# Rework of the last output GEMM and of the closing layer norm for the second row tile

A Trainium2 kernel in Tile, reviewed for correctness before it was run.

## The reference

~~~python
import jax, jax.numpy as jnp
from jax import lax
import numpy as np
D_MODEL = 2048
BATCH = 1
SEQ = 256
DEPTH = 1
D_MIX = D_MODEL
D_POOL = D_MIX // 2
D_LRU = D_MIX - D_POOL
POOL_WINDOWS = (2, 4, 8, 16)
N_POOL_GROUPS = len(POOL_WINDOWS)
POOL_GROUP = D_POOL // N_POOL_GROUPS
N_LRU_HEADS = 8
LRU_HEAD = D_LRU // N_LRU_HEADS
CONV_WIDTH = 4
CONV_PAD = (1, 2)
RG_C = 8.0
D_FF = 4 * D_MODEL
LN_EPS = 1e-5
DEEPNORM_ALPHA = (2 * DEPTH) ** 0.25
DEEPNORM_BETA = (8 * DEPTH) ** -0.25
kernel_name = "hybrid_pool_rglru_deepnorm_encoder"
def layer_norm(x, g, b):
    xf = x.astype(jnp.float32)
    mu = jnp.mean(xf, axis=-1, keepdims=True)
    var = jnp.mean(jnp.square(xf - mu), axis=-1, keepdims=True)
    y = (xf - mu) * lax.rsqrt(var + LN_EPS) * g.astype(jnp.float32) + b.astype(jnp.float32)
    return y.astype(x.dtype)
def window_mean(u, w):
    S = u.shape[1]
    c = jnp.pad(jnp.cumsum(u.astype(jnp.float32), axis=1), ((0, 0), (1, 0), (0, 0)))
    t = jnp.arange(S)
    lo = jnp.clip(t - w // 2, 0, S)
    hi = jnp.clip(t + w // 2, 0, S)
    s = jnp.take(c, hi, axis=1) - jnp.take(c, lo, axis=1)
    cnt = (hi - lo).astype(jnp.float32)
    return s / cnt[None, :, None]
def multiscale_pool(u, w_pool, pool_scale):
    B, S, _ = u.shape
    ug = u.reshape(B, S, N_POOL_GROUPS, POOL_GROUP)
    means = jnp.stack([window_mean(ug[:, :, g], w) for g, w in enumerate(POOL_WINDOWS)], axis=2)
    d = (means - ug.astype(jnp.float32)).astype(u.dtype)
    out = jnp.einsum('bsgi,gio->bsgo', d, w_pool).reshape(B, S, D_POOL)
    return out * pool_scale
def depthwise_conv(u, conv_w, conv_b):
    y = lax.conv_general_dilated(u, conv_w, window_strides=(1,), padding=[CONV_PAD],
                                 dimension_numbers=('NWC', 'WIO', 'NWC'),
                                 feature_group_count=u.shape[-1])
    return y + conv_b
def _combine(c1, c2):
    a1, b1 = c1
    a2, b2 = c2
    return a1 * a2, a2 * b1 + b2
def linear_scan(a, b, reverse):
    return lax.associative_scan(_combine, (a, b), reverse=reverse, axis=1)[1]
def rg_lru_bidirectional(xc, w_a, b_a, w_i, b_i, lam):
    B, S, C = xc.shape
    xh = xc.reshape(B, S, N_LRU_HEADS, LRU_HEAD)
    pre_r = jnp.einsum('bshi,nhio->nbsho', xh, w_a).reshape(2, B, S, C)
    pre_i = jnp.einsum('bshi,nhio->nbsho', xh, w_i).reshape(2, B, S, C)
    r = jax.nn.sigmoid(pre_r.astype(jnp.float32) + b_a.astype(jnp.float32)[:, None, None, :])
    i = jax.nn.sigmoid(pre_i.astype(jnp.float32) + b_i.astype(jnp.float32)[:, None, None, :])
    log_a = -RG_C * r * jax.nn.softplus(-lam.astype(jnp.float32))[:, None, None, :]
    a = jnp.exp(log_a)
    mult = jnp.sqrt(-jnp.expm1(2.0 * log_a))
    b = mult * i * xc.astype(jnp.float32)[None]
    h_fwd = linear_scan(a[0], b[0], False)
    h_bwd = linear_scan(a[1], b[1], True)
    return (h_fwd + h_bwd).astype(xc.dtype)
def hybrid_mixer(x, w_in, w_pool, pool_scale, conv_w, conv_b,
                 w_rg_a, b_rg_a, w_rg_i, b_rg_i, rg_lambda, w_out):
    proj = jnp.einsum('bsd,de->bse', x, w_in)
    u_pool = proj[..., :D_POOL]
    u_rec = proj[..., D_POOL:D_POOL + D_LRU]
    u_gate = proj[..., D_POOL + D_LRU:]
    y_pool = multiscale_pool(u_pool, w_pool, pool_scale)
    xc = depthwise_conv(u_rec, conv_w, conv_b)
    h = rg_lru_bidirectional(xc, w_rg_a, b_rg_a, w_rg_i, b_rg_i, rg_lambda)
    y_rec = h * jax.nn.gelu(u_gate)
    y = jnp.concatenate([y_pool, y_rec], axis=-1)
    return jnp.einsum('bse,ed->bsd', y, w_out)
def squared_relu_mlp(x, w1, w2):
    h = jnp.square(jax.nn.relu(jnp.einsum('bsd,df->bsf', x, w1)))
    return jnp.einsum('bsf,fd->bsd', h, w2)
def setup_inputs(seed: int = 0) -> dict:
    key = jax.random.key(seed)
    ks = jax.random.split(key, 20)
    f32 = jnp.float32
    def nrm(k, shape, scale):
        return jax.random.normal(k, shape, f32) * scale
    x = jax.random.normal(ks[0], (BATCH, SEQ, D_MODEL), f32)
    ln_mix_g = 1.0 + nrm(ks[1], (DEPTH, D_MODEL), 0.02)
    ln_mix_b = nrm(ks[2], (DEPTH, D_MODEL), 0.02)
    w_in = nrm(ks[3], (DEPTH, D_MODEL, D_POOL + 2 * D_LRU), D_MODEL ** -0.5)
    w_pool = nrm(ks[4], (DEPTH, N_POOL_GROUPS, POOL_GROUP, POOL_GROUP), POOL_GROUP ** -0.5)
    pool_scale = 1.0 + nrm(ks[5], (DEPTH, D_POOL), 0.1)
    conv_w = nrm(ks[6], (DEPTH, CONV_WIDTH, 1, D_LRU), CONV_WIDTH ** -0.5)
    conv_b = nrm(ks[7], (DEPTH, D_LRU), 0.02)
    w_rg_a = nrm(ks[8], (DEPTH, 2, N_LRU_HEADS, LRU_HEAD, LRU_HEAD), LRU_HEAD ** -0.5)
    b_rg_a = nrm(ks[9], (DEPTH, 2, D_LRU), 0.02)
    w_rg_i = nrm(ks[10], (DEPTH, 2, N_LRU_HEADS, LRU_HEAD, LRU_HEAD), LRU_HEAD ** -0.5)
    b_rg_i = nrm(ks[11], (DEPTH, 2, D_LRU), 0.02)
    u = jax.random.uniform(ks[12], (DEPTH, 2, D_LRU), f32, minval=0.9, maxval=0.999)
    s = u ** (1.0 / RG_C)
    rg_lambda = jnp.log(s) - jnp.log1p(-s)
    w_out = nrm(ks[13], (DEPTH, D_MIX, D_MODEL), D_MIX ** -0.5 * DEEPNORM_BETA)
    ln_ffn_g = 1.0 + nrm(ks[14], (DEPTH, D_MODEL), 0.02)
    ln_ffn_b = nrm(ks[15], (DEPTH, D_MODEL), 0.02)
    w_mlp_in = nrm(ks[16], (DEPTH, D_MODEL, D_FF), D_MODEL ** -0.5 * DEEPNORM_BETA)
    w_mlp_out = nrm(ks[17], (DEPTH, D_FF, D_MODEL), D_FF ** -0.5 * DEEPNORM_BETA)
    return {"x": x, "ln_mix_g": ln_mix_g, "ln_mix_b": ln_mix_b, "w_in": w_in,
            "w_pool": w_pool, "pool_scale": pool_scale, "conv_w": conv_w, "conv_b": conv_b,
            "w_rg_a": w_rg_a, "b_rg_a": b_rg_a, "w_rg_i": w_rg_i, "b_rg_i": b_rg_i,
            "rg_lambda": rg_lambda, "w_out": w_out, "ln_ffn_g": ln_ffn_g, "ln_ffn_b": ln_ffn_b,
            "w_mlp_in": w_mlp_in, "w_mlp_out": w_mlp_out}
def reference(x, ln_mix_g, ln_mix_b, w_in, w_pool, pool_scale, conv_w, conv_b,
              w_rg_a, b_rg_a, w_rg_i, b_rg_i, rg_lambda, w_out, ln_ffn_g, ln_ffn_b,
              w_mlp_in, w_mlp_out):
    for l in range(DEPTH):
        mix = hybrid_mixer(x, w_in[l], w_pool[l], pool_scale[l], conv_w[l], conv_b[l],
                           w_rg_a[l], b_rg_a[l], w_rg_i[l], b_rg_i[l], rg_lambda[l], w_out[l])
        x = layer_norm(DEEPNORM_ALPHA * x + mix, ln_mix_g[l], ln_mix_b[l])
        ffn = squared_relu_mlp(x, w_mlp_in[l], w_mlp_out[l])
        x = layer_norm(DEEPNORM_ALPHA * x + ffn, ln_ffn_g[l], ln_ffn_b[l])
    return x
_drawn_inputs = setup_inputs
def setup_inputs(seed=0):
    import zlib
    import numpy as np
    out = dict(_drawn_inputs(seed))
    spreads = {}
    factors = {'ln_mix_g': 2.702,
     'ln_mix_b': 2.741,
     'b_rg_a': 64.0,
     'b_rg_i': 47.915,
     'ln_ffn_g': 7.729,
     'ln_ffn_b': 7.644}
    for name, (base, spread) in spreads.items():
        noise = np.random.default_rng([zlib.crc32(name.encode()), seed]).standard_normal(out[name].shape)
        drawn = base * np.exp(spread * noise) if base else spread * noise
        out[name] = __import__('jax').numpy.asarray(drawn.astype(out[name].dtype))
    for name, factor in factors.items():
        out[name] = (out[name] * factor).astype(out[name].dtype)
    return out
~~~

## The kernel before

This version passed the check below.

~~~python
from collections import deque
from contextlib import ExitStack
import concourse.bass as bass
import concourse.tile as tile
from concourse import mybir
from concourse.masks import make_identity
from concourse._compat import with_exitstack
F32 = mybir.dt.float32
F32R = mybir.dt.float32r
AF = mybir.ActivationFunctionType
ALU = mybir.AluOpType
P = 128
D = 2048
S = 256
KD = D // P
NT = S // P
ALPHA = 2.0 ** 0.25
EPS = 1e-5
PADL = 8
NCB = 7
LOOK = 4
HEAD = (("SP", 0, 256), ("ACT", 256, 256), ("SP", 512, 512), ("ACT", 1024, 1024))
LAG = 3
NKEEP = 8
HOLD = 7
CRA = 1.3
CRD = 2.0
NXB = 2
NWARM = 7
CUT1 = (0, 512, 1024, 1536, 2048)
CUT2 = (0, 256, 512, 768, 1024, 1344, 1664, 2048)
CUT3 = (0, 512, 1024, 1536, 2048)
LNE = {mybir.EngineType.DVE, mybir.EngineType.Activation}
NRAW = 4
@with_exitstack
def tile_encoder_block(ctx: ExitStack, tc: tile.TileContext, head_d, xT_d, x_d, w_in_d, w_rg_d, w_pool_d,
                       w_out_d, w1_d, w2_d, par_d, rcnt_d, gmix_d, bmix_d, gffn_d, bffn_d, out):
    nc = tc.nc
    ctx.enter_context(tc.manual_schedule(engines={mybir.EngineType.PE, mybir.EngineType.SP}))
    cst = ctx.enter_context(tc.tile_pool(name="cst", bufs=1))
    big = ctx.enter_context(tc.tile_pool(name="big", bufs=1))
    actp = ctx.enter_context(tc.tile_pool(name="actp", bufs=8))
    rawp = ctx.enter_context(tc.tile_pool(name="rawp", bufs=NRAW))
    wp = ctx.enter_context(tc.tile_pool(name="wp", bufs=NCB))
    psum = ctx.enter_context(tc.tile_pool(name="psum", bufs=8, space=bass.MemoryType.PSUM))
    seq = [0]
    def nm(base):
        seq[0] += 1
        return f"{base}_{seq[0]}"
    def ps_tile():
        return psum.tile([P, 512], F32, tag="ps", name=nm("ps"))
    def split(hi, lo, raw):
        nc.scalar.copy(out=hi, in_=raw)
        nc.vector.tensor_tensor(out=lo, in0=raw, in1=hi.bitcast(F32), op=ALU.subtract)
    class Slots:
        def __init__(self, pool, bufs):
            self.pool, self.bufs, self.used = pool, bufs, []
        def free(self):
            return len(self.used) < self.bufs or released[self.used[-self.bufs]]
    slots = [Slots(wp, NCB)]
    order, ready, released = [], [], []
    pos = [0]
    raws = [rawp]
    defer = [False]
    lows = []
    def put_lows():
        for hi, lo, raw in lows:
            nc.vector.tensor_tensor(out=lo, in0=raw, in1=hi.bitcast(F32), op=ALU.subtract)
        lows.clear()
    def pump(n):
        for _ in range(n):
            if len(ready) < len(order):
                emit_next()
    def emit_head(hi, lo):
        def part(a, w):
            return head_d[a * P:(a + w) * P].rearrange("(p c) -> p c", p=P)
        flat = land[:, :2048]
        for eng, a, w in HEAD:
            eng = {"SP": nc.sync, "ACT": nc.scalar}[eng]
            eng.dma_start(out=flat[:, a:a + w], in_=part(a, w))
        for k in range(4):
            c = slice(k * 256, k * 256 + 256)
            if k == 0:
                nc.vector.tensor_copy(out=hi[:, c], in_=head[:, k, 256:])
            split_x(k, head[:, k, :256].rearrange("p (t j) -> p t j", t=NT))
            if k == 0:
                nc.vector.tensor_tensor(out=lo[:, c], in0=head[:, k, 256:], in1=hi[:, c].bitcast(F32), op=ALU.subtract)
            else:
                split(hi[:, c], lo[:, c], head[:, k, 256:])
    def emit_next():
        i = len(ready)
        s = next((s for s in slots if s.free()), None)
        if s is None:
            return False
        s.used.append(i)
        rp_ = raws[i % len(raws)]
        hi = s.pool.tile([P, 1024], F32R, tag="whi", name=nm("whi"))
        lo = s.pool.tile([P, 1024], F32R, tag="wlo", name=nm("wlo"))
        if i == 0:
            with tc.manual_schedule(engines=LNE):
                emit_head(hi, lo)
            ready.append((hi, lo, i))
            released.append(False)
            return True
        raw = rp_.tile([P, 1024], F32, tag="raw", name=nm("raw"))
        src = source(order[i])
        w = src.shape[1]
        if i in (2, 4, 6):
            load_x(i // 2)
        nc.sync.dma_start(out=raw[:, :w], in_=src)
        if i in (2, 4, 6):
            split_x(slice(i * 2, i * 2 + 4), at_x(i // 2))
        if not defer[0]:
            split(hi[:, :w], lo[:, :w], raw[:, :w])
        else:
            nc.scalar.copy(out=hi, in_=raw)
            lows.append((hi, lo, raw))
        ready.append((hi, lo, i))
        released.append(False)
        return True
    def take(*key):
        while pos[0] in aside:
            pos[0] += 1
        i = pos[0]
        pos[0] += 1
        assert order[i] == key
        while len(ready) <= i:
            assert emit_next()
        while len(ready) < min(i + 1 + LOOK, len(order)) and emit_next():
            pass
        return ready[i]
    def give(w):
        released[w[2]] = True
    def ask(key):
        i = len(ready)
        order.insert(i, key)
        aside.add(i)
        emit_next()
        return i
    aside = set()
    lanes = [deque(), deque()]
    credit = [0.0, 0.0]
    clock = [0]
    def step(j):
        lane = lanes[j]
        if not lane:
            return False
        job = lane[0]
        if job[1] > clock[0] or (job[2] is not None and not job[2]()):
            return False
        got = next(job[0], None)
        if got is None:
            lane.popleft()
            return True
        a, d, lag, cond = (tuple(got) + (0, 0, 0, None)[len(got):])
        credit[0] -= a
        credit[1] -= d
        job[1], job[2] = clock[0] + lag, cond
        return True
    def side():
        clock[0] += 1
        credit[0] = min(credit[0] + CRA, 2 * CRA)
        credit[1] = min(credit[1] + CRD, 2 * CRD)
        while credit[0] > 0 and credit[1] > 0:
            if not any([step(j) for j in range(2)]):
                break
    def drain(cond):
        while not cond():
            if not any([step(j) for j in range(2)]):
                clock[0] += 1
    def start_job(j, gen):
        lanes[j].append([gen, 0, None])
    def source(key):
        kind, idx = key[0], key[1:]
        ap = {"in": w_in_d, "rg": w_rg_d, "pool": w_pool_d, "out": w_out_d, "w1": w1_d, "w2": w2_d}[kind]
        return ap[idx] if len(idx) > 1 else ap[idx[0]]
    def ord_in(p):
        order.extend(("in", p, kg) for kg in range(4))
    def ord_out(n, kgs):
        order.extend(("out", n, kg) for kg in kgs)
    lowk, highk = range(0, 4), range(4, 8)
    plan = [("pool", 1), ("pool", 2), ("rec", 1), ("pool", 3), ("rec", 2), ("gate", 0), ("rec", 3), ("gate", 1),
            ("out", 0), ("gate", 2), ("out", 1), ("gate", 3), ("out", 2), ("out", 3)]
    base = {"rec": 0, "pool": 4, "gate": 8}
    order.extend(("in", p, kg) for kg in range(4) for p in (0, 4))
    for kind, i in plan:
        if kind == "out":
            ord_out(i, lowk)
        else:
            ord_in(base[kind] + i)
    for n in range(4):
        ord_out(n, highk)
    for q in range(4):
        if q == 0:
            order.extend(("w1", p, kg) for kg in range(4) for p in range(2))
        order.extend(("w1", q * 8 + p, kg) for p in range(2 if q == 0 else 0, 8) for kg in range(4))
        order.extend(("w2", q, n, kg) for n in range(4) for kg in range(8))
    def mm(out_ap, lhsT, rhs, start=False, stop=False):
        nc.tensor.matmul(out_ap, lhsT=lhsT, rhs=rhs, start=start, stop=stop)
    xT = big.tile([P, KD, NT, 2, P], F32R, tag="xT", name="xT")
    z = big.tile([P, NT, D], F32, tag="z", name="z")
    land = z.rearrange("p t c -> p (t c)")
    head = land[:, :2048].rearrange("p (k c) -> p k c", k=4)
    def at_x(kg):
        a = {1: 2048, 2: 3072, 3: 0}[kg]
        return land[:, a:a + 1024].rearrange("p (k t j) -> p k t j", k=4, t=NT)
    def load_x(kg):
        nc.sync.dma_start(out=at_x(kg), in_=xT_d[kg - 1])
    def split_x(k, raw):
        split(xT[:, k, :, 0, :], xT[:, k, :, 1, :], raw)
    def ps_pair():
        return [ps_tile().rearrange("p (t h j) -> p t h j", t=NT, h=2) for _ in range(2)]
    def wide_some(ps, w, xs, kg, low, kks=range(4), stop=False):
        for kk in kks:
            k = kg * 4 + kk
            for n in range(2):
                c = slice(kk * 256 + n * P, kk * 256 + n * P + P)
                if low:
                    mm(ps[n][:, :, 1, :], w[1][:, c], xs[:, k, :, 0, :], stop=(stop and kk == 3))
                else:
                    mm(ps[n], w[0][:, c], xs[:, k], start=(k == 0), stop=(stop and kk == 3))
    def wide_mms(ps, w, xs, kg, piece=4, low_first=False):
        for k0 in range(0, 4, piece):
            for low in (low_first, not low_first):
                wide_some(ps, w, xs, kg, low, range(k0, k0 + piece), kg == 3 and low != low_first)
        give(w)
    def gemm_in(*pairs):
        pss = [ps_pair() for _ in pairs]
        for kg in range(4):
            for ps, pair in zip(pss, pairs):
                w = take("in", pair, kg)
                wide_mms(ps, w, xT, kg, 1 if w[2] == 0 else 4, len(pairs) == 1 and kg % 2 == 1)
                side()
        return pss
    def join(out, ps):
        for n in range(2):
            o = out[:, n].rearrange("p (t j) -> p t j", t=NT)
            nc.scalar.copy(out=o, in_=ps[n][:, :, 1, :])
            nc.vector.tensor_tensor(out=o, in0=ps[n][:, :, 0, :], in1=o, op=ALU.add)
    def act_mms(ps, a, kk, t, w, first, last, h=0):
        n = ps.shape[-1]
        c = slice(kk * 512 + h * n, kk * 512 + h * n + n)
        mm(ps, a[:, kk, t, 0], w[0][:, c], start=first)
        mm(ps, a[:, kk, t, 0], w[1][:, c])
        mm(ps, a[:, kk, t, 1], w[0][:, c], stop=last)
    yT = [None] * 8
    def gemm_out(key, acts, n, kgs, evac, hold=0, between=None, during=None):
        ps = [[ps_tile()] for _ in range(NT)]
        if hold:
            ps[1] = [p[:, :256] for p in (ps[1][0], ps_tile())]
        kgs = list(kgs)
        held = []
        def one(t, kg, w, part=None):
            for h, p in enumerate(ps[t]):
                if part is None or h == part:
                    for kk in range(2):
                        act_mms(p, acts[kg], kk, t, w, kg == kgs[0] and kk == 0, kg == kgs[-1] and kk == 1, h)
        for x, kg in enumerate(kgs):
            w = take(*key, n, kg)
            if key == ("out",):
                drain(lambda: yT[kg] is not None)
            one(0, kg, w)
            if x < len(kgs) - hold:
                one(1, kg, w)
                give(w)
            else:
                held.append((kg, w))
            if during is not None and x == 4:
                during()
            side()
        evac(0, n, ps[0][0])
        if between is not None:
            between()
        for h in range(len(ps[1])):
            for kg, w in held:
                one(1, kg, w, h)
                if h:
                    give(w)
            evac(1, n, ps[1][h], h)
    stats = [None] * NT
    def evac_add(scale, stat):
        def f(t, n, ps, h=0):
            w = ps.shape[-1]
            zs = z[:, t, n * 512 + h * w:n * 512 + h * w + w]
            if scale is None:
                nc.vector.tensor_tensor(out=zs, in0=zs, in1=ps, op=ALU.add)
            else:
                nc.vector.scalar_tensor_tensor(out=zs, in0=zs, scalar=scale, in1=ps, op0=ALU.mult, op1=ALU.add)
            if stat:
                nc.vector.bn_stats(out=stats[t][:, n + h], in_=zs)
        return f
    with ExitStack() as cA:
        hsp = cA.enter_context(tc.tile_pool(name="hsp", bufs=4))
        rp = cA.enter_context(tc.tile_pool(name="rp", bufs=1))
        sp2 = cA.enter_context(tc.tile_pool(name="sp2", bufs=2))
        par = cst.tile([P, 8, 12], F32, tag="par", name="par")
        rcnt = rp.tile([P, 4, S], F32, tag="rcnt", name="rcnt")
        def rec_in(pair, ps):
            u = sp2.tile([P, 2, S + 4], F32, tag="u", name=nm("u"))
            nc.gpsimd.memset(u[:, :, 0:1], 0.0)
            nc.gpsimd.memset(u[:, :, S + 1:S + 4], 0.0)
            join(u[:, :, 1:S + 1], ps)
            return u
        spl = {}
        def softplus():
            lam = par[:, :, 9:11]
            def small(n):
                return cst.tile([P, 8, 2], F32, tag=n, name=n)
            e, v, zz, z2, acc, sp4, sp8 = (small(n) for n in ("sp_e", "sp_v", "sp_z", "sp_z2", "sp_a", "sp4", "sp8"))
            tiny = cst.tile([P, 1], F32, tag="tiny", name="tiny")
            nc.vector.memset(tiny, 1e-34)
            spl.update(sp4=sp4, sp8=sp8, tiny=tiny)
            nc.vector.tensor_scalar(out=v, in0=lam, scalar1=-1.0, scalar2=None, op0=ALU.mult)
            nc.vector.tensor_tensor(out=v, in0=v, in1=lam, op=ALU.max)
            nc.scalar.activation(out=e, in_=v, func=AF.Exp, scale=-1.0)
            nc.vector.tensor_scalar(out=z2, in0=e, scalar1=2.0, scalar2=None, op0=ALU.add)
            nc.vector.reciprocal(out=z2, in_=z2)
            nc.vector.tensor_tensor(out=zz, in0=e, in1=z2, op=ALU.mult)
            nc.vector.tensor_tensor(out=z2, in0=zz, in1=zz, op=ALU.mult)
            yield 1.4, 1.0
            nc.vector.tensor_scalar(out=acc, in0=z2, scalar1=2.0 / 19, scalar2=2.0 / 17, op0=ALU.mult, op1=ALU.add)
            for d in (15, 13, 11, 9, 7, 5, 3, 1):
                nc.vector.tensor_tensor(out=acc, in0=acc, in1=z2, op=ALU.mult)
                nc.vector.tensor_scalar(out=acc, in0=acc, scalar1=2.0 / d, scalar2=None, op0=ALU.add)
                if d in (13, 9, 5):
                    yield 0, 0.8
            nc.vector.tensor_tensor(out=acc, in0=acc, in1=zz, op=ALU.mult)
            nc.vector.tensor_scalar(out=v, in0=lam, scalar1=-1.0, scalar2=0.0, op0=ALU.mult, op1=ALU.max)
            nc.vector.tensor_tensor(out=acc, in0=acc, in1=v, op=ALU.add)
            nc.vector.tensor_scalar(out=sp4, in0=acc, scalar1=4.0, scalar2=None, op0=ALU.mult)
            nc.vector.tensor_scalar(out=sp8, in0=acc, scalar1=-8.0, scalar2=None, op0=ALU.mult)
            yield 0, 0.8
        hs = [None] * 4
        def rec_job(pair, u):
            if pair == 0:
                yield from softplus()
            xc = sp2.tile([P, 2, S], F32, tag="xc", name=nm("xc"))
            for n in range(2):
                c = pair * 2 + n
                nc.scalar.activation(out=xc[:, n], in_=u[:, n, 0:S], func=AF.Identity, scale=par[:, c, 0:1],
                                     bias=par[:, c, 4:5])
                for j in range(1, 4):
                    nc.vector.scalar_tensor_tensor(out=xc[:, n], in0=u[:, n, j:j + S], scalar=par[:, c, j:j + 1],
                                                   in1=xc[:, n], op0=ALU.mult, op1=ALU.add)
                yield 0.4, 1.2
            xh = rp.tile([P, 2, 2, S], F32R, tag="xh", name=nm("xh"))
            split(xh[:, :, 0], xh[:, :, 1], xc)
            wi = ask(("rg", pair))
            yield 1.5, 1.7, LAG, lambda: len(ready) > wi
            whi, wlo = ready[wi][:2]
            r = rp.tile([P, 2, 2, S], F32, tag="r", name=nm("r"))
            i = rp.tile([P, 2, 2, S], F32, tag="i", name=nm("i"))
            t = rp.tile([P, 2, 2, S], F32, tag="t", name=nm("t"))
            e = rp.tile([P, 2, 2, S], F32, tag="e", name=nm("e"))
            for n in range(2):
                for m, dst in ((0, r), (1, i)):
                    ps = ps_tile().rearrange("p (d s) -> p d s", d=2)
                    for d in range(2):
                        o = (m * 4 + d * 2 + n) * P
                        mm(ps[:, d], whi[:, o:o + P], xh[:, n, 0], start=(d == 0))
                        mm(ps[:, d], whi[:, o:o + P], xh[:, n, 1])
                        mm(ps[:, d], wlo[:, o:o + P], xh[:, n, 0], stop=(d == 1))
                    for d in range(2):
                        nc.scalar.activation(out=dst[:, n, d], in_=ps[:, d], func=AF.Sigmoid,
                                             bias=par[:, pair * 2 + n, 5 + 2 * m + d:6 + 2 * m + d])
                if n == 1:
                    give(ready[wi])
                yield 1.45, 0
            nc.vector.tensor_tensor(out=i, in0=i, in1=xc[:, :, None, :].to_broadcast([P, 2, 2, S]), op=ALU.mult)
            nds = [(n, d) for n in range(2) for d in range(2)]
            for n, d in nds:
                nc.scalar.activation(out=t[:, n, d], in_=r[:, n, d], func=AF.Tanh,
                                     scale=spl["sp4"][:, pair * 2 + n, d:d + 1])
            yield 1.6, 1.13
            for n, d in nds:
                nc.scalar.activation(out=e[:, n, d], in_=r[:, n, d], func=AF.Exp,
                                     scale=spl["sp8"][:, pair * 2 + n, d:d + 1])
            yield 2.9, 0
            nc.vector.scalar_tensor_tensor(out=r, in0=e, scalar=1.0, in1=t, op0=ALU.add, op1=ALU.mult)
            nc.scalar.activation(out=t, in_=t, func=AF.Sqrt, bias=spl["tiny"])
            yield 2.3, 1.13
            nc.vector.tensor_scalar(out=r, in0=r, scalar1=-1.0, scalar2=1.0, op0=ALU.mult, op1=ALU.add)
            nc.vector.scalar_tensor_tensor(out=t, in0=e, scalar=1.0, in1=t, op0=ALU.add, op1=ALU.mult)
            yield 0, 1.7
            nc.vector.tensor_tensor(out=i, in0=i, in1=t, op=ALU.mult)
            yield 0, 1.13
            for n in range(2):
                nc.vector.tensor_tensor_scan(out=e[:, n, 0], data0=r[:, n, 0], data1=i[:, n, 0], initial=0.0,
                                             op0=ALU.mult, op1=ALU.add)
                nc.vector.tensor_tensor_scan(out=e[:, n, 1, ::-1], data0=r[:, n, 1, ::-1], data1=i[:, n, 1, ::-1],
                                             initial=0.0, op0=ALU.mult, op1=ALU.add)
                yield 0, 0.67
            h = hsp.tile([P, 2, S], F32, tag="hs", name=nm("hs"))
            nc.vector.tensor_tensor(out=h, in0=e[:, :, 0], in1=e[:, :, 1], op=ALU.add)
            hs[pair] = h
            yield 0, 0.6
        def act_tile():
            return actp.tile([P, 2, NT, 2, P], F32R, tag="act", name=nm("act"))
        def pool_in(g, ps):
            L = S + 2 * PADL
            u = sp2.tile([P, 2, L], F32, tag="pu", name=nm("pu"))
            nc.gpsimd.memset(u[:, :, 0:PADL], 0.0)
            nc.gpsimd.memset(u[:, :, PADL + S:L], 0.0)
            join(u[:, :, PADL:PADL + S], ps)
            return u
        def gate_in(ps):
            g = sp2.tile([P, 2, S + 2 * PADL], F32, tag="pu", name=nm("gu"))[:, :, :S]
            join(g, ps)
            return g
        def pool_job(g, u):
            cur = u
            lo_, hi_ = -PADL, S + PADL
            half = 1
            for st in range(g + 1):
                a = 1 if st == 0 else half // 2
                b = 0 if st == 0 else half // 2
                nlo, nhi = lo_ + a, hi_ - b
                nxt = rp.tile([P, 2, S + 2 * PADL], F32, tag=f"ps{st % 2}", name=nm("psum"))
                w = nhi - nlo
                o = nlo + PADL
                nc.vector.tensor_tensor(out=nxt[:, :, o:o + w], in0=cur[:, :, o - a:o - a + w],
                                        in1=cur[:, :, o + b:o + b + w], op=ALU.add)
                cur, lo_, hi_ = nxt, nlo, nhi
                half *= 2
                yield 0, 0.63
            d = rp.tile([P, 2, S], F32, tag="pd", name=nm("pd"))
            nc.vector.tensor_tensor(out=d, in0=cur[:, :, PADL:PADL + S],
                                    in1=rcnt[:, g, None, :].to_broadcast([P, 2, S]), op=ALU.mult)
            nc.vector.tensor_tensor(out=d, in0=d, in1=u[:, :, PADL:PADL + S], op=ALU.subtract)
            yield 0, 1.2
            dh = rp.tile([P, 2, 2, S], F32R, tag="dh", name=nm("dh"))
            split(dh[:, :, 0], dh[:, :, 1], d)
            wi = ask(("pool", g))
            yield 1.0, 1.2, LAG, lambda: len(ready) > wi
            whi, wlo = ready[wi][:2]
            ps = ps_tile().rearrange("p (o s) -> p o s", o=2)
            for o in range(2):
                for k in range(2):
                    b = k * 256 + o * P
                    mm(ps[:, o], whi[:, b:b + P], dh[:, k, 0], start=(o == 0 and k == 0))
                    mm(ps[:, o], whi[:, b:b + P], dh[:, k, 1])
                    mm(ps[:, o], wlo[:, b:b + P], dh[:, k, 0], stop=(o == 1 and k == 1))
            give(ready[wi])
            a = act_tile()
            yT[g] = a
            psv = ps.rearrange("p o (t j) -> p o t j", t=NT)
            for o in range(2):
                sc = par[:, g * 2 + o, 11:12]
                nc.scalar.activation(out=a[:, o, :, 0], in_=psv[:, o], func=AF.Copy, scale=sc)
                nc.vector.scalar_tensor_tensor(out=a[:, o, :, 1], in0=psv[:, o], scalar=sc,
                                               in1=a[:, o, :, 0].bitcast(F32), op0=ALU.mult, op1=ALU.subtract)
            yield 0.75, 0.8
        def gate_job(pair, g):
            yield 0, 0, 0, lambda: hs[pair] is not None
            nc.scalar.activation(out=g, in_=g, func=AF.Gelu_apprx_tanh)
            nc.vector.tensor_tensor(out=g, in0=g, in1=hs[pair], op=ALU.mult)
            yield 1.8, 0.6
            a = act_tile()
            split(a[:, :, :, 0], a[:, :, :, 1], g.rearrange("p n (t j) -> p n t j", t=NT))
            yT[4 + pair] = a
            yield 0.5, 0.6
        warm = cst.tile([P, P], mybir.dt.bfloat16, tag="warm", name="warm")
        nc.gpsimd.memset(warm, 0.0)
        wps = ps_tile()
        for _ in range(NWARM):
            mm(wps.rearrange("p (k j) -> p k j", k=4), warm, warm[:, None, :].to_broadcast([P, 4, P]), start=True, stop=True)
        ps_r, ps_p = gemm_in(0, 4)
        nc.sync.dma_start(out=par, in_=par_d)
        nc.sync.dma_start(out=rcnt, in_=rcnt_d.partition_broadcast(P))
        start_job(0, rec_job(0, rec_in(0, ps_r)))
        start_job(1, pool_job(0, pool_in(0, ps_p)))
        for kind, i in plan:
            if kind == "out":
                gemm_out(("out",), yT, i, lowk, evac_add(ALPHA, False))
                continue
            ps, = gemm_in(base[kind] + i)
            if kind == "rec":
                start_job(0, rec_job(i, rec_in(i, ps)))
            elif kind == "pool":
                start_job(1, pool_job(i, pool_in(i, ps)))
            else:
                start_job(1, gate_job(i, gate_in(ps)))
            if (kind, i) == ("pool", 3):
                nc.sync.dma_start(out=z, in_=x_d.rearrange("t p c -> p t c"))
        drain(lambda: not lanes[0] and not lanes[1])
    with ExitStack() as cB:
        gbp = cB.enter_context(tc.tile_pool(name="gbp", bufs=1))
        tp = cB.enter_context(tc.tile_pool(name="tp", bufs=2))
        ident = gbp.tile([P, P], F32, tag="ident", name="ident")
        make_identity(nc, ident)
        epst = gbp.tile([P, 1], F32, tag="eps", name="epst")
        nc.vector.memset(epst, EPS)
        dummy = gbp.tile([P, 1], F32, tag="dummy", name="dummy")
        def load_gb(g_d, b_d):
            gb = gbp.tile([P, 2, D], F32, tag="gb", name=nm("gb"))
            nc.sync.dma_start(out=gb[:, 0], in_=g_d.partition_broadcast(P))
            nc.sync.dma_start(out=gb[:, 1], in_=b_d.partition_broadcast(P))
            return gb
        def new_stats(*groups):
            for t in range(NT):
                stats[t] = gbp.tile([P, groups[t], 6], F32, tag=f"st{t}", name=nm("st"))
        def ln_apply(t, cuts, last=None, fill=0, cuts2=None, begun=None):
            mv = gbp.tile([P, 2], F32, tag=f"mv{t}", name=nm("mv"))
            v = gbp.tile([P, 4], F32, tag=f"lv{t}", name=nm("lv"))
            pieces = [slice(a, b) for a, b in zip(cuts, cuts[1:])]
            pieces2 = [slice(a, b) for a, b in zip(cuts2, cuts2[1:])] if cuts2 else pieces
            def first(c):
                nc.vector.scalar_tensor_tensor(out=z[:, t, c], in0=z[:, t, c], scalar=mv[:, 0:1], in1=gb[:, 0, c],
                                               op0=ALU.subtract, op1=ALU.mult)
            def second(c):
                nc.vector.scalar_tensor_tensor(out=z[:, t, c], in0=z[:, t, c], scalar=v[:, 3:4], in1=gb[:, 1, c],
                                               op0=ALU.mult, op1=ALU.add)
                if last is not None:
                    last(c)
            todo = deque(pieces)
            def some(n=1):
                while todo and n:
                    first(todo.popleft())
                    n -= 1
            nc.vector.bn_aggr(out=mv, in_=stats[t])
            nc.scalar.activation(out=v[:, 1:2], in_=mv[:, 1:2], func=AF.Sqrt, bias=epst)
            nc.vector.tensor_scalar(out=v[:, 0:1], in0=mv[:, 1:2], scalar1=EPS, scalar2=None, op0=ALU.add)
            some()
            if begun is not None:
                begun()
            nc.vector.reciprocal(out=v[:, 1:2], in_=v[:, 1:2])
            some()
            nc.vector.tensor_tensor(out=v[:, 2:3], in0=v[:, 1:2], in1=v[:, 1:2], op=ALU.mult)
            some(fill)
            nc.vector.tensor_tensor(out=v[:, 2:3], in0=v[:, 2:3], in1=v[:, 0:1], op=ALU.mult)
            some(fill)
            nc.vector.tensor_scalar(out=v[:, 2:3], in0=v[:, 2:3], scalar1=-0.5, scalar2=1.5, op0=ALU.mult, op1=ALU.add)
            some(1 - fill)
            nc.vector.tensor_tensor(out=v[:, 3:4], in0=v[:, 1:2], in1=v[:, 2:3], op=ALU.mult)
            nc.vector.scalar_tensor_tensor(out=v[:, 2:3], in0=mv[:, 0:1], scalar=-1.0, in1=v[:, 3:4],
                                           op0=ALU.mult, op1=ALU.mult)
            for c in pieces2:
                while todo and todo[0].start < c.stop:
                    some()
                second(c)
        new_stats(4, 4)
        nc.scalar.activation(out=dummy, in_=yT[7][:, 0, 0, 0, 0:1].bitcast(F32), func=AF.Sqrt, scale=0.0, bias=epst)
        x1T = big.tile([P, KD, NT, 2, P], F32R, tag="xT", name="x1T")
        def flip(t, n):
            ps = ps_tile().rearrange("p (k j) -> p k j", k=4)
            for kk in range(4):
                k = n * 4 + kk
                nc.tensor.transpose(out=ps[:, kk], in_=z[:, t, k * P:(k + 1) * P], identity=ident)
            d = slice(n * 4, n * 4 + 4)
            hi, lo = (x1T[:, d, t, h, :] for h in range(2))
            nc.scalar.copy(out=hi, in_=ps)
            return lambda: nc.vector.tensor_tensor(out=lo, in0=ps, in1=hi.bitcast(F32), op=ALU.subtract)
        gemm_out(("out",), yT, 0, highk, evac_add(None, True))
        wx = cB.enter_context(tc.tile_pool(name="wx", bufs=NXB))
        slots.append(Slots(wx, NXB))
        raws.append(cB.enter_context(tc.tile_pool(name="rawx", bufs=NRAW)))
        gb = load_gb(gmix_d, bmix_d)
        gemm_out(("out",), yT, 1, highk, evac_add(None, True))
        evac = evac_add(None, True)
        pss = {(n, t): ps_tile() for n in (2, 3) for t in range(NT)}
        held = {}
        def out_mms(n, t, kg):
            for kk in range(2):
                act_mms(pss[n, t], yT[kg], kk, t, held[n, kg], kg == 4 and kk == 0, kg == 7 and kk == 1)
        for n in (2, 3):
            for kg in highk:
                held[n, kg] = take("out", n, kg)
                out_mms(n, 0, kg)
            evac(0, n, pss[n, 0])
        region = ExitStack()
        region.enter_context(tc.manual_schedule(engines=LNE))
        ln_apply(0, CUT1)
        defer[0] = True
        for n in (2, 3):
            for kg in highk:
                out_mms(n, 1, kg)
                give(held[n, kg])
                pump(1)
                if n == 3:
                    for j in {4: (0,), 5: (1,)}.get(kg, ()):
                        flip(0, j)()
            evac(1, n, pss[n, 1])
        def relu2(ps):
            a = actp.tile([P, 2, NT, 2, P], F32R, tag="act", name=nm("act"))
            for n in range(2):
                cr = tp.tile([P, NT, P], F32, tag="cr", name=nm("cr"))
                nc.scalar.copy(out=cr, in_=ps[n][:, :, 1, :])
                s = tp.tile([P, NT, P], F32, tag="s", name=nm("s"))
                nc.vector.tensor_tensor(out=s, in0=ps[n][:, :, 0, :], in1=cr, op=ALU.add)
                nc.vector.scalar_tensor_tensor(out=s, in0=s, scalar=0.0, in1=s, op0=ALU.max, op1=ALU.mult)
                split(a[:, n, :, 0], a[:, n, :, 1], s)
            return a
        def cols(kk, n):
            return slice(kk * 256 + n * P, kk * 256 + n * P + P)
        def gemm_mlp1(pair):
            ps = ps_pair()
            ws = []
            def some(kgs, low):
                for kg in kgs:
                    while len(ws) <= kg:
                        ws.append(take("w1", pair, len(ws)))
                    wide_some(ps, ws[kg], x1T, kg, low, stop=(kg == 3 and not low))
            some((0, 1), False)
            some((0, 1), True)
            give(ws[0])
            give(ws[1])
            some((2, 3), True)
            some((2, 3), False)
            give(ws[2])
            give(ws[3])
            return relu2(ps)
        def gemm_mlp1_first():
            pss = [ps_pair() for _ in range(2)]
            held = {}
            for kg in range(4):
                for x in range(2):
                    held[x, kg] = take("w1", x, kg)
            def mms(kg, f, xs=(0, 1)):
                for x in xs:
                    for kk in range(4):
                        for n in range(2):
                            f(pss[x][n], held[x, kg], cols(kk, n), kg * 4 + kk)
            def early(ps, w, c, k):
                mm(ps[:, 0], w[0][:, c], x1T[:, k, 0], start=(k == 0))
            late = [flip(0, 2), flip(0, 3)]
            late[0]()
            for kg in range(3):
                mms(kg, early)
            flips = []
            def flipped(kg):
                flips[kg]()
                mms(kg, lambda ps, w, c, k: mm(ps[:, 1], w[0][:, c], x1T[:, k, 1]))
            def begun():
                late[1]()
                mms(3, early, (0,))
            def on_piece(c):
                n = c.start // 512
                flips.append(flip(1, n))
                if n:
                    flipped(n - 1)
                else:
                    mms(3, early, (1,))
            ln_apply(1, CUT1, on_piece, begun=begun)
            flipped(3)
            put_lows()
            region.close()
            defer[0] = False
            for kg in range(4):
                mms(kg, lambda ps, w, c, k: mm(ps[:, :, 1, :], w[1][:, c], x1T[:, k, :, 0, :], stop=(k == KD - 1)))
                for x in range(2):
                    give(held[x, kg])
                pump(2)
            return [relu2(ps) for ps in pss]
        def finish_first():
            ln_apply(0, CUT2, lambda c: nc.sync.dma_start(out=out[0, :P, c], in_=z[:, 0, c]), 1, CUT3)
        pre = {}
        def prepare():
            gbs = big.tile([P, KD, NT, 2, P], F32R, tag="xT", name="gbs")
            parts = gbs.rearrange("p k t h j -> p (k t h j)").rearrange("p (a h c) -> p a h c", a=2, h=2)
            idr = gbp.tile([P, P], F32R, tag="idr", name="idr")
            nc.scalar.copy(out=idr, in_=ident)
            for n in range(3):
                c = slice(n * 512, n * 512 + 512)
                split(parts[:, :, 0, c], parts[:, :, 1, c], gb[:, :, c])
                nc.vector.tensor_tensor(out=z[:, 1, c], in0=z[:, 1, c], in1=gb[:, 0, c], op=ALU.mult)
            pre.update(parts=parts, idr=idr)
        def finish_last():
            parts, idr, zt = pre["parts"], pre["idr"], z[:, 1]
            blocks = [slice(n * 512, n * 512 + 512) for n in range(3)]
            mv = gbp.tile([P, 2], F32, tag="mv1", name=nm("mv"))
            v = gbp.tile([P, 6], F32, tag="lz1", name=nm("lv"))
            dg = gbp.tile([P, 2, P], F32R, tag="dg", name="dg")
            us = [ps_tile() for _ in blocks]
            def first(a, b):
                nc.vector.scalar_tensor_tensor(out=zt[:, a:b], in0=zt[:, a:b], scalar=mv[:, 0:1], in1=gb[:, 0, a:b],
                                               op0=ALU.subtract, op1=ALU.mult)
            for u, c in zip(us, blocks):
                mm(u, idr, parts[:, 1, 0, c], start=True)
                mm(u, idr, parts[:, 1, 1, c])
            keep = ps_tile().rearrange("p (k j) -> p k j", k=4)
            for _ in range(NKEEP):
                mm(keep, warm, warm[:, None, :].to_broadcast([P, 4, P]), start=True, stop=True)
            nc.vector.bn_aggr(out=mv, in_=stats[1])
            nc.scalar.activation(out=v[:, 1:2], in_=mv[:, 1:2], func=AF.Sqrt, bias=epst)
            nc.vector.tensor_scalar(out=v[:, 0:1], in0=mv[:, 1:2], scalar1=EPS, scalar2=None, op0=ALU.add)
            nc.vector.tensor_scalar(out=v[:, 5:6], in0=mv[:, 0:1], scalar1=-1.0, scalar2=None, op0=ALU.mult)
            first(1536, 1792)
            nc.vector.reciprocal(out=v[:, 1:2], in_=v[:, 1:2])
            nc.vector.scalar_tensor_tensor(out=v[:, 2:3], in0=v[:, 1:2], scalar=v[:, 0:1], in1=v[:, 1:2],
                                           op0=ALU.mult, op1=ALU.mult)
            nc.vector.tensor_scalar(out=v[:, 2:3], in0=v[:, 2:3], scalar1=-0.5, scalar2=1.5, op0=ALU.mult, op1=ALU.add)
            nc.vector.scalar_tensor_tensor(out=v[:, 4:5], in0=v[:, 2:3], scalar=v[:, 1:2], in1=v[:, 5:6],
                                           op0=ALU.mult, op1=ALU.mult)
            nc.vector.tensor_tensor(out=v[:, 3:4], in0=v[:, 1:2], in1=v[:, 2:3], op=ALU.mult)
            nc.scalar.activation(out=dg[:, 0], in_=ident, func=AF.Copy, scale=v[:, 4:5])
            def second(a, b):
                nc.vector.scalar_tensor_tensor(out=zt[:, a:b], in0=zt[:, a:b], scalar=v[:, 3:4], in1=gb[:, 1, a:b],
                                               op0=ALU.mult, op1=ALU.add)
            def store(eng, a, b):
                eng.dma_start(out=out[0, P:2 * P, a:b], in_=zt[:, a:b])
            first(1792, 2048)
            nc.vector.scalar_tensor_tensor(out=dg[:, 1], in0=ident, scalar=v[:, 4:5], in1=dg[:, 0].bitcast(F32),
                                           op0=ALU.mult, op1=ALU.subtract)
            second(1536, 2048)
            store(nc.sync, 1536, 2048)
            for u, c in zip(us, blocks):
                mm(u, dg[:, 0], parts[:, 0, 0, c])
                mm(u, dg[:, 0], parts[:, 0, 1, c])
                mm(u, dg[:, 1], parts[:, 0, 0, c], stop=True)
                for a in range(0, 512, 512 if c.start < 1024 else 256):
                    b = a + (512 if c.start < 1024 else 256)
                    o = slice(c.start + a, c.start + b)
                    nc.vector.scalar_tensor_tensor(out=zt[:, o], in0=zt[:, o], scalar=v[:, 3:4], in1=u[:, a:b],
                                                   op0=ALU.mult, op1=ALU.add)
                    store(nc.scalar if o.stop == 1536 or c.start == 512 else nc.sync, o.start, o.stop)
        for q in range(4):
            hT = gemm_mlp1_first() if q == 0 else []
            hT += [gemm_mlp1(q * 8 + p) for p in range(len(hT), 8)]
            if q == 3:
                new_stats(4, 5)
                gb = load_gb(gffn_d, bffn_d)
            for n in range(4):
                last = q == 3 and n == 3
                gemm_out(("w2", q), hT, n, range(8), evac_add(ALPHA if q == 0 else None, q == 3),
                         HOLD if last else 0, finish_first if last else None, prepare if last else None)
        with tc.manual_schedule(engines=LNE):
            finish_last()
_OUT = (1, S, D)
def _layout(inp):
    import numpy as np
    g = {k: np.asarray(v) for k, v in inp.items()}
    x = g["x"][0]
    a = {}
    xT = x.reshape(NT, P, KD, P).transpose(3, 2, 0, 1)
    w = g["w_in"][0]
    w = np.concatenate([w[:, 1024:2048], w[:, :1024], w[:, 2048:]], axis=1)
    a["w_in"] = w.reshape(4, 4, P, 12, 256).transpose(3, 0, 2, 1, 4).reshape(12, 4, P, 1024)
    first = a["w_in"][0, 0].reshape(P, 4, 256)
    first = np.concatenate([xT[:, :4].reshape(P, 4, S), first], axis=2)
    first = first.reshape(P, 2048)
    head = np.concatenate([first[:, k:k + n].ravel() for _, k, n in HEAD])
    rest = xT[:, 4:].reshape(P, 3, 4, NT, P).transpose(1, 0, 2, 3, 4)
    a = {"head": head, "xT": rest, "x": x.reshape(NT, P, D), **a}
    wr = np.stack([g["w_rg_a"][0], g["w_rg_i"][0]]).reshape(2, 2, 4, 2, P, P)
    a["w_rg"] = wr.transpose(2, 4, 0, 1, 3, 5).reshape(4, P, 1024)
    a["w_pool"] = g["w_pool"][0].reshape(4, 2, P, 256).transpose(0, 2, 1, 3).reshape(4, P, 512)
    a["w_out"] = g["w_out"][0].reshape(8, 2, P, 4, 512).transpose(3, 0, 2, 1, 4).reshape(4, 8, P, 1024)
    a["w1"] = g["w_mlp_in"][0].reshape(4, 4, P, 32, 256).transpose(3, 0, 2, 1, 4).reshape(32, 4, P, 1024)
    a["w2"] = g["w_mlp_out"][0].reshape(4, 8, 2, P, 4, 512).transpose(0, 4, 1, 3, 2, 5).reshape(4, 4, 8, P, 1024)
    rows = [g["conv_w"][0, j, 0] for j in range(4)] + [g["conv_b"][0]]
    rows += [g["b_rg_a"][0, 0], g["b_rg_a"][0, 1], g["b_rg_i"][0, 0], g["b_rg_i"][0, 1]]
    rows += [g["rg_lambda"][0, 0], g["rg_lambda"][0, 1], g["pool_scale"][0]]
    a["par"] = np.stack(rows).reshape(12, 8, P).transpose(2, 1, 0)
    cnt = np.zeros((4, S), np.float32)
    for i, win in enumerate((2, 4, 8, 16)):
        tt = np.arange(S)
        cnt[i] = np.clip(tt + win // 2, 0, S) - np.clip(tt - win // 2, 0, S)
    a["rcnt"] = np.float32(1.0) / cnt
    a["gmix"], a["bmix"] = g["ln_mix_g"][0], g["ln_mix_b"][0]
    a["gffn"], a["bffn"] = g["ln_ffn_g"][0], g["ln_ffn_b"][0]
    return {k: np.ascontiguousarray(v) for k, v in a.items()}
def kernel(**inputs):
    import numpy as _np
    import concourse.bacc as _bacc
    import concourse.tile as _tile
    from concourse import mybir as _mybir
    from concourse.bass_utils import run_bass_kernel_spmd as _run
    nc = _bacc.Bacc("TRN2", target_bir_lowering=False, num_devices=1)
    arrays, args = {}, []
    for name, a in _layout(inputs).items():
        arrays[f"in_{name}"] = a
        args.append(nc.dram_tensor(f"in_{name}", a.shape, _mybir.dt.from_np(a.dtype), kind="ExternalInput").ap())
    args.append(nc.dram_tensor("out", _OUT, _mybir.dt.from_np(_np.dtype("float32")), kind="ExternalOutput").ap())
    with _tile.TileContext(nc) as tc:
        tile_encoder_block(tc, *args)
    r = _run(nc, [arrays], core_ids=[0])
    return r.results[0]["out"]
~~~

## The change

The special cases for the final tile move out of `gemm_out` into a new `gemm_last`. The second row tile's last 512 columns are summed in two steps, so that only the last `SPLIT` weight groups remain after the partial sum is folded into `z`. The final 256 columns are completed inside PSUM by multiplying the hi/lo parts of `z` with the identity, so statistics and normalisation read PSUM directly. The PE-side affine path, which forms the shift in PSUM, is widened from three blocks to four to take work off the Vector engine.

~~~diff
--- before.py
+++ after.py
@@ -22,8 +22,9 @@
 HEAD = (("SP", 0, 256), ("ACT", 256, 256), ("SP", 512, 512), ("ACT", 1024, 1024))
 LAG = 3
 NKEEP = 8
 HOLD = 7
+SPLIT = 2
 CRA = 1.3
 CRD = 2.0
 NXB = 2
 NWARM = 7
@@ -243,52 +244,33 @@
         mm(ps, a[:, kk, t, 0], w[0][:, c], start=first)
         mm(ps, a[:, kk, t, 0], w[1][:, c])
         mm(ps, a[:, kk, t, 1], w[0][:, c], stop=last)
     yT = [None] * 8
-    def gemm_out(key, acts, n, kgs, evac, hold=0, between=None, during=None):
-        ps = [[ps_tile()] for _ in range(NT)]
-        if hold:
-            ps[1] = [p[:, :256] for p in (ps[1][0], ps_tile())]
+    def gemm_out(key, acts, n, kgs, evac):
+        ps = [ps_tile() for _ in range(NT)]
         kgs = list(kgs)
-        held = []
-        def one(t, kg, w, part=None):
-            for h, p in enumerate(ps[t]):
-                if part is None or h == part:
-                    for kk in range(2):
-                        act_mms(p, acts[kg], kk, t, w, kg == kgs[0] and kk == 0, kg == kgs[-1] and kk == 1, h)
-        for x, kg in enumerate(kgs):
+        for kg in kgs:
             w = take(*key, n, kg)
             if key == ("out",):
                 drain(lambda: yT[kg] is not None)
-            one(0, kg, w)
-            if x < len(kgs) - hold:
-                one(1, kg, w)
-                give(w)
-            else:
-                held.append((kg, w))
-            if during is not None and x == 4:
-                during()
+            for t in range(NT):
+                for kk in range(2):
+                    act_mms(ps[t], acts[kg], kk, t, w, kg == kgs[0] and kk == 0, kg == kgs[-1] and kk == 1)
+            give(w)
             side()
-        evac(0, n, ps[0][0])
-        if between is not None:
-            between()
-        for h in range(len(ps[1])):
-            for kg, w in held:
-                one(1, kg, w, h)
-                if h:
-                    give(w)
-            evac(1, n, ps[1][h], h)
+        for t in range(NT):
+            evac(t, n, ps[t])
     stats = [None] * NT
     def evac_add(scale, stat):
-        def f(t, n, ps, h=0):
+        def f(t, n, ps):
             w = ps.shape[-1]
-            zs = z[:, t, n * 512 + h * w:n * 512 + h * w + w]
+            zs = z[:, t, n * 512:n * 512 + w]
             if scale is None:
                 nc.vector.tensor_tensor(out=zs, in0=zs, in1=ps, op=ALU.add)
             else:
                 nc.vector.scalar_tensor_tensor(out=zs, in0=zs, scalar=scale, in1=ps, op0=ALU.mult, op1=ALU.add)
             if stat:
-                nc.vector.bn_stats(out=stats[t][:, n + h], in_=zs)
+                nc.vector.bn_stats(out=stats[t][:, n], in_=zs)
         return f
     with ExitStack() as cA:
         hsp = cA.enter_context(tc.tile_pool(name="hsp", bufs=4))
         rp = cA.enter_context(tc.tile_pool(name="rp", bufs=1))
@@ -658,74 +640,107 @@
             gbs = big.tile([P, KD, NT, 2, P], F32R, tag="xT", name="gbs")
             parts = gbs.rearrange("p k t h j -> p (k t h j)").rearrange("p (a h c) -> p a h c", a=2, h=2)
             idr = gbp.tile([P, P], F32R, tag="idr", name="idr")
             nc.scalar.copy(out=idr, in_=ident)
+            c = slice(1536, 1792)
+            split(parts[:, :, 0, c], parts[:, :, 1, c], gb[:, :, c])
             for n in range(3):
                 c = slice(n * 512, n * 512 + 512)
                 split(parts[:, :, 0, c], parts[:, :, 1, c], gb[:, :, c])
                 nc.vector.tensor_tensor(out=z[:, 1, c], in0=z[:, 1, c], in1=gb[:, 0, c], op=ALU.mult)
             pre.update(parts=parts, idr=idr)
-        def finish_last():
+        def finish_last(ps):
             parts, idr, zt = pre["parts"], pre["idr"], z[:, 1]
-            blocks = [slice(n * 512, n * 512 + 512) for n in range(3)]
+            blocks = [slice(n * 512, min(n * 512 + 512, 1792)) for n in (3, 0, 1, 2)]
+            c3 = slice(1792, 2048)
             mv = gbp.tile([P, 2], F32, tag="mv1", name=nm("mv"))
             v = gbp.tile([P, 6], F32, tag="lz1", name=nm("lv"))
             dg = gbp.tile([P, 2, P], F32R, tag="dg", name="dg")
             us = [ps_tile() for _ in blocks]
-            def first(a, b):
-                nc.vector.scalar_tensor_tensor(out=zt[:, a:b], in0=zt[:, a:b], scalar=mv[:, 0:1], in1=gb[:, 0, a:b],
-                                               op0=ALU.subtract, op1=ALU.mult)
-            for u, c in zip(us, blocks):
-                mm(u, idr, parts[:, 1, 0, c], start=True)
-                mm(u, idr, parts[:, 1, 1, c])
             keep = ps_tile().rearrange("p (k j) -> p k j", k=4)
             for _ in range(NKEEP):
                 mm(keep, warm, warm[:, None, :].to_broadcast([P, 4, P]), start=True, stop=True)
+            nc.vector.bn_stats(out=stats[1][:, 4], in_=ps)
             nc.vector.bn_aggr(out=mv, in_=stats[1])
             nc.scalar.activation(out=v[:, 1:2], in_=mv[:, 1:2], func=AF.Sqrt, bias=epst)
             nc.vector.tensor_scalar(out=v[:, 0:1], in0=mv[:, 1:2], scalar1=EPS, scalar2=None, op0=ALU.add)
             nc.vector.tensor_scalar(out=v[:, 5:6], in0=mv[:, 0:1], scalar1=-1.0, scalar2=None, op0=ALU.mult)
-            first(1536, 1792)
+            nc.vector.scalar_tensor_tensor(out=zt[:, c3], in0=ps, scalar=mv[:, 0:1], in1=gb[:, 0, c3],
+                                           op0=ALU.subtract, op1=ALU.mult)
             nc.vector.reciprocal(out=v[:, 1:2], in_=v[:, 1:2])
             nc.vector.scalar_tensor_tensor(out=v[:, 2:3], in0=v[:, 1:2], scalar=v[:, 0:1], in1=v[:, 1:2],
                                            op0=ALU.mult, op1=ALU.mult)
             nc.vector.tensor_scalar(out=v[:, 2:3], in0=v[:, 2:3], scalar1=-0.5, scalar2=1.5, op0=ALU.mult, op1=ALU.add)
             nc.vector.scalar_tensor_tensor(out=v[:, 4:5], in0=v[:, 2:3], scalar=v[:, 1:2], in1=v[:, 5:6],
                                            op0=ALU.mult, op1=ALU.mult)
             nc.vector.tensor_tensor(out=v[:, 3:4], in0=v[:, 1:2], in1=v[:, 2:3], op=ALU.mult)
             nc.scalar.activation(out=dg[:, 0], in_=ident, func=AF.Copy, scale=v[:, 4:5])
-            def second(a, b):
-                nc.vector.scalar_tensor_tensor(out=zt[:, a:b], in0=zt[:, a:b], scalar=v[:, 3:4], in1=gb[:, 1, a:b],
-                                               op0=ALU.mult, op1=ALU.add)
-            def store(eng, a, b):
-                eng.dma_start(out=out[0, P:2 * P, a:b], in_=zt[:, a:b])
-            first(1792, 2048)
+            def store(eng, c):
+                eng.dma_start(out=out[0, P:2 * P, c], in_=zt[:, c])
+            nc.vector.scalar_tensor_tensor(out=zt[:, c3], in0=zt[:, c3], scalar=v[:, 3:4], in1=gb[:, 1, c3],
+                                           op0=ALU.mult, op1=ALU.add)
+            store(nc.sync, c3)
             nc.vector.scalar_tensor_tensor(out=dg[:, 1], in0=ident, scalar=v[:, 4:5], in1=dg[:, 0].bitcast(F32),
                                            op0=ALU.mult, op1=ALU.subtract)
-            second(1536, 2048)
-            store(nc.sync, 1536, 2048)
-            for u, c in zip(us, blocks):
-                mm(u, dg[:, 0], parts[:, 0, 0, c])
-                mm(u, dg[:, 0], parts[:, 0, 1, c])
-                mm(u, dg[:, 1], parts[:, 0, 0, c], stop=True)
-                for a in range(0, 512, 512 if c.start < 1024 else 256):
-                    b = a + (512 if c.start < 1024 else 256)
-                    o = slice(c.start + a, c.start + b)
-                    nc.vector.scalar_tensor_tensor(out=zt[:, o], in0=zt[:, o], scalar=v[:, 3:4], in1=u[:, a:b],
+            for n, (u, c) in enumerate(zip(us, blocks)):
+                w = c.stop - c.start
+                mm(u[:, :w], dg[:, 0], parts[:, 0, 0, c])
+                mm(u[:, :w], dg[:, 0], parts[:, 0, 1, c])
+                mm(u[:, :w], dg[:, 1], parts[:, 0, 0, c], stop=True)
+                pw = 256 if n == 3 else w
+                for a in range(0, w, pw):
+                    o = slice(c.start + a, c.start + a + pw)
+                    nc.vector.scalar_tensor_tensor(out=zt[:, o], in0=zt[:, o], scalar=v[:, 3:4], in1=u[:, a:a + pw],
                                                    op0=ALU.mult, op1=ALU.add)
-                    store(nc.scalar if o.stop == 1536 or c.start == 512 else nc.sync, o.start, o.stop)
+                    store(nc.scalar if n == 2 or a else nc.sync, o)
+        def gemm_last(acts, evac):
+            ps = [ps_tile() for _ in range(NT)]
+            held = []
+            cut = 8 - SPLIT
+            def one(p, t, kg, w, a, b, h=0):
+                for kk in range(2):
+                    act_mms(p, acts[kg], kk, t, w, kg == a and kk == 0, b is not None and kg == b - 1 and kk == 1, h)
+            for kg in range(8):
+                w = take("w2", 3, 3, kg)
+                one(ps[0], 0, kg, w, 0, 8)
+                if kg < 8 - HOLD:
+                    one(ps[1], 1, kg, w, 0, cut)
+                    give(w)
+                else:
+                    held.append((kg, w))
+                if kg == 4:
+                    prepare()
+            evac(0, 3, ps[0])
+            finish_first()
+            for kg, w in held[:-SPLIT]:
+                one(ps[1], 1, kg, w, 0, cut)
+                give(w)
+            nc.vector.tensor_tensor(out=z[:, 1, 1536:], in0=z[:, 1, 1536:], in1=ps[1], op=ALU.add)
+            zs = pre["parts"][:, 0, :, 1792:]
+            split(zs[:, 0], zs[:, 1], z[:, 1, 1792:])
+            half = [ps_tile()[:, :256] for _ in range(2)]
+            for kg, w in held[-SPLIT:]:
+                one(half[0], 1, kg, w, cut, 8, 0)
+            evac(1, 3, half[0])
+            c = slice(1536, 1792)
+            nc.vector.tensor_tensor(out=z[:, 1, c], in0=z[:, 1, c], in1=gb[:, 0, c], op=ALU.mult)
+            for kg, w in held[-SPLIT:]:
+                one(half[1], 1, kg, w, cut, None, 1)
+                give(w)
+            for part in range(2):
+                mm(half[1], pre["idr"], zs[:, part], stop=(part == 1))
+            with tc.manual_schedule(engines=LNE):
+                finish_last(half[1])
         for q in range(4):
             hT = gemm_mlp1_first() if q == 0 else []
             hT += [gemm_mlp1(q * 8 + p) for p in range(len(hT), 8)]
             if q == 3:
                 new_stats(4, 5)
                 gb = load_gb(gffn_d, bffn_d)
-            for n in range(4):
-                last = q == 3 and n == 3
-                gemm_out(("w2", q), hT, n, range(8), evac_add(ALPHA if q == 0 else None, q == 3),
-                         HOLD if last else 0, finish_first if last else None, prepare if last else None)
-        with tc.manual_schedule(engines=LNE):
-            finish_last()
+            evac = evac_add(ALPHA if q == 0 else None, q == 3)
+            for n in range(4 if q < 3 else 3):
+                gemm_out(("w2", q), hT, n, range(8), evac)
+        gemm_last(hT, evac)
 _OUT = (1, S, D)
 def _layout(inp):
     import numpy as np
     g = {k: np.asarray(v) for k, v in inp.items()}
~~~

## The check

The check is the build for the chip, then a run in the instruction-level simulator with its race detector on. The run must end, and the outputs must be finite and agree with the reference within bounds. The ways it can end:

A. it passes
B. a data race: two accesses to the same memory (SBUF, PSUM or DRAM) that nothing orders, a PSUM bank conflict among them
C. a semaphore race: a wait that different increments can meet, or an increment or clear that is not ordered with a wait and can change what the wait sees
D. deadlock or hang: instructions wait on each other for ever, whether the build finds the cycle, the simulator stops, or the run times out
E. NaN or inf turns up in an output or on the way
F. wrong values: finite, but they differ from the reference by more than the check allows
G. a read of memory that was never written or still holds another tile's data, or an access out of bounds
H. the build refuses the kernel: no space, an operand or instruction that the hardware rules do not allow, or a check of the builder such as low-precision accumulation
I. the chip stops the program with an error

## The review, before the run

**Weight groups and slots.** `HOLD = 7` and `SPLIT = 2` give `cut = 6`. Group 0 is used and given at once, and groups 1..7 are held. `held[:-SPLIT]` is groups 1..5, each given after its use on `ps[1]`. Groups 6 and 7 feed `half[0]`, then `half[1]`, and are given in the second loop. Seven held pairs fit in `NCB + NXB = 9` slots. The key `("w2", 3, 3, kg)` matches the tail of `order`, so the assert in `take` holds.

**PSUM slots.** The new tail creates two `ps`, two `half`, four `us` and one `keep`, which is nine tiles on eight banks. `ps[0]` and `ps[1]` are evacuated before `keep` and the `us` tiles are first written, so no slot wait closes a cycle.

**Split accumulation.** `ps[1]` starts at group 0 and stops at group 5. Its sum goes into `z[:, 1, 1536:]`. `half[0]` starts at `kg == cut`, stops at group 7 and is added by `evac(1, 3, half[0])`, with statistics in slot 3. `half[1]` starts at `cut` with `b=None` and is closed by `mm(half[1], pre["idr"], zs[:, part], stop=(part == 1))`. It therefore holds the complete `z` for columns 1792..2047. The `h` offset in `act_mms` picks columns 0 or 256 of the 512, which is right.

**Reuse of `parts`.** `zs` overwrites gamma columns 1792..2047. `prepare` never fills those columns, since it splits 0..1535 and 1536..1791, and no block reads gamma there. The `xT` slot is free once the last `gemm_mlp1` has finished.

**Statistics.** `new_stats(4, 5)` gives row tile 1 five groups: three of 512 and two of 256. Multiplication by gamma follows the statistics in each column range. `bn_stats` on `half[1]` and the following `scalar_tensor_tensor` each take one PSUM input.

**Columns 1792..2047.** The Vector path subtracts the mean, multiplies by gamma, scales by `v[:, 3:4]` and adds `gb[:, 1, c3]`. This is complete.

**The four `us` blocks: least trust.** The old code opened each bank with `mm(u, idr, parts[:, 1, 0, c], start=True)` and `mm(u, idr, parts[:, 1, 1, c])`. These cleared the written-bits and put beta into PSUM. Both lines are gone and nothing replaces them. `idr` is still unpacked in `finish_last` but is unused there, and `parts[:, 1]` is split but no longer read.

The first write to each `u` is now `mm(u[:, :w], dg[:, 0], parts[:, 0, 0, c])`, with `start=False`. The PSUM page of the Trainium skill says such a matmul adds where the bit is set and overwrites where it is clear. It also says Vector and Scalar accesses never change the bits. All eight banks carried earlier groups, so the bits are largely set and the product is added to an old tile's sum.

If the bits were clear, `u` would be only `-mean * rstd * gamma`. The evacuation `z * gamma * rstd + u` then has no beta term. `ln_ffn_b` has a spread of about 0.02 × 7.644 ≈ 0.15 against outputs with a spread of about 7.7. The loss covers 1792 of 2048 columns in rows 128..255. Either way the values are wrong, and stale sums make them worse.

**Failure class.** The old bank contents are finite, so NaN is unlikely. Tile orders the slot handover, so no race is expected. The kernel already relies on start-less matmuls into columns a tile has not written (`mm(ps[:, 1], ...)` in `gemm_mlp1_first`), so a build refusal of that form is unlikely. The open question is whether the simulator counts an accumulate over an earlier tile's bytes as a refused read, which would be G. The likelier result is an add according to the written-bits and a mismatch at comparison.

A 2%, B 2%, C 1%, D 2%, E 4%, F 60%, G 24%, H 4%, I 1%.

Forecast: F.

## The result

The version read memory that it had not written, or went out of bounds.

~~~text
RuntimeError: Attempt to read data for psum tensor ps_1439_8408 (id: 168) accessed memory that's potentially conflicting with
  - ps_1368_7918 (line 52, id: 161)
~~~

## The repair

A later version passed the same check. Against the failing version:

~~~diff
--- before.py
+++ after.py
@@ -656,6 +656,9 @@
             v = gbp.tile([P, 6], F32, tag="lz1", name=nm("lv"))
             dg = gbp.tile([P, 2, P], F32R, tag="dg", name="dg")
             us = [ps_tile() for _ in blocks]
+            for u, c in zip(us, blocks):
+                mm(u[:, :c.stop - c.start], idr, parts[:, 1, 0, c], start=True)
+                mm(u[:, :c.stop - c.start], idr, parts[:, 1, 1, c])
             keep = ps_tile().rearrange("p (k j) -> p k j", k=4)
             for _ in range(NKEEP):
                 mm(keep, warm, warm[:, None, :].to_broadcast([P, 4, P]), start=True, stop=True)
~~~

## Why

**Fault.** The change removed the two matmuls that opened each `us` bank in `finish_last`: `mm(u, idr, parts[:, 1, 0, c], start=True)` and `mm(u, idr, parts[:, 1, 1, c])`. The first write to each `u` then became `mm(u[:, :w], dg[:, 0], parts[:, 0, 0, c])`. The helper's default is `start=False`, so this matmul accumulates. Nothing had cleared the written-bits of the bank for the new tile.

**The two names.** Numbered tile names come from `nm`, so they can be counted back from the first `us` tile.
- `mv` and `v` of `finish_last`, the two `half` tiles, and `mv` and `v` of `finish_first` are six names.
- Four weight groups are emitted inside `gemm_last`, with three names each: twelve names. The other four groups were fetched earlier through `LOOK`.
- The two `ps` tiles of `gemm_last` are two more, so its `ps[0]` lies 20 names before the first `us`.
- Each `gemm_out` takes two PSUM names and eight fetches of three, which is 26 names. The second `ps` tile for `q == 3`, `n == 1` therefore lies 20 + 52 − 1 = 71 names back.

1439 − 71 = 1368. The ids agree: from that tile, the PSUM tiles in order are two for `n == 2`, two and two in `gemm_last`, then the first `us`. That is 161 + 7 = 168. So `ps_1439` is the first `us` tile, and `ps_1368` is the row-tile-1 sum of an earlier `w2` GEMM.

With eight slots in rotation, tile 168 would be expected to follow tile 160. In the failing version `keep` is written before any `us`, so it would take that slot and leave 161's to the first `us`. This fits the message, but no allocation listing is shown.

**The read.** The bank's earlier group wrote all 512 columns, beginning with a start. Its evacuation on the Vector engine did not change the bits. By the PSUM page of the Trainium skill, a matmul without the first flag adds where a bit is set, so the first `dg` matmul has to read the old contents. Those bytes still belonged to `ps_1368`. The message names a tensor and not an instruction. The refusal of this accumulate is the reading that fits, and it comes before any comparison of outputs.

**Repair.** The loop over `zip(us, blocks)` restores both identity matmuls, now with the width `c.stop - c.start`. The `start=True` one clears the bits and makes the tile's first access an overwrite. The second adds the low part of beta. The three `dg` matmuls then accumulate onto the tile's own data.

This is a cure and not a silencing. It also restores beta, without which `u` would hold only −mean·rstd·gamma. Putting `start=True` on the first `dg` matmul alone should stop the refused read but leave beta out of columns 0..1791 of row tile 1 (not run). The whole repair concerns this fault, and no line of it is unrelated.

**Not settled.** The run stopped at this read, so the size of the output error the failing version would have produced is not shown.

## On a chip

Yes, it would do harm: by the PSUM page of the Trainium skill, the chip would add the product to whatever the earlier group left where its bits are set, and would raise no error. By the code, beta would also be missing, so columns 0..1791 of rows 128..255 would be wrong.

## The review in hindsight

The review named the cause exactly: the two opening matmuls are gone, the next one has `start=False`, and the old bits are "largely set". It then chose F and gave G 24%.

The step that went wrong is "The likelier result is an add according to the written-bits and a mismatch at comparison." Its own argument that the bits were set makes the accumulate a read of an earlier tile's bytes. A refused read stops the run before any comparison.

It cited `mm(ps[:, 1], ...)` in `gemm_mlp1_first` only against a build refusal, and no build refusal came. It did not hold the same example against G. There, `early` has already issued `start=(k == 0)` into the same bank, so the bits are clear and the write overwrites. No matmul with a start is issued into any `us` tile. That difference was visible in the code and pointed to G.

## What to carry to other kernels

When a matmul that opens an accumulation group is moved or removed, find the new first matmul into each PSUM tile and check that it carries the start flag, or that an earlier start into the same bank and quadrants cleared the bits and no matmul has written its columns there since. Without a start, a recycled bank whose bits are set is read, and where its bytes still belong to an earlier tile the simulator refuses that read before any values are compared. Check also what the removed matmul added to the sum, because a start flag alone does not bring it back.
